# A change to a kernel

A Trainium2 kernel in raw Bass. Each change is traced through the code before it is run; then its result is given, and at the end why.

## The inputs

From the reference program:

~~~python
D_MODEL = 1024
BATCH = 1
SEQ = 256
DEPTH = 2
ATTN_HEAD_DIM = 64
ATTN_HEADS = D_MODEL // (2 * ATTN_HEAD_DIM)
ATTN_WIDTH = ATTN_HEADS * 2 * ATTN_HEAD_DIM
Q_BLOCK = 128
NUM_BUCKETS = 32
MAX_EXACT = NUM_BUCKETS // 2
MAX_DISTANCE = 128
SSD_D_INNER = 2 * D_MODEL
SSD_HEAD_DIM = 64
SSD_HEADS = SSD_D_INNER // SSD_HEAD_DIM
SSD_GROUPS = 4
SSD_D_STATE = 128
SSD_CONV = 4
SSD_CHUNK = 128
SSD_CONV_DIM = SSD_D_INNER + 2 * SSD_GROUPS * SSD_D_STATE
SSD_IN_DIM = 2 * SSD_D_INNER + 2 * SSD_GROUPS * SSD_D_STATE + SSD_HEADS
FFN_DIM = D_MODEL * 7 // 2
N_EXPERTS = 8
TOP_K = 2
NORM_EPS = 1e-6
kernel_name = "hybrid_diffattn_ssd_moe"
_drawn_inputs = setup_inputs
def setup_inputs(seed: int = 0) -> dict:
    key = jax.random.key(seed)
    ks = iter(jax.random.split(key, 40))
    n_even = (DEPTH + 1) // 2
    n_odd = DEPTH // 2
    def nrm(shape, scale):
        return jax.random.normal(next(ks), shape, jnp.float32) * scale
    def gain(shape):
        return 1.0 + nrm(shape, 0.02)
    dt0 = jnp.exp(jax.random.uniform(next(ks), (n_odd, SSD_HEADS), jnp.float32)
                  * (math.log(0.1) - math.log(0.001)) + math.log(0.001))
    dt_bias = dt0 + jnp.log(-jnp.expm1(-dt0))
    a_log = jnp.log(jax.random.uniform(next(ks), (n_odd, SSD_HEADS), jnp.float32, minval=1.0, maxval=16.0))
    return {
        "x": nrm((BATCH, SEQ, D_MODEL), 1.0),
        "rel_bias": nrm((NUM_BUCKETS, ATTN_HEADS), 0.5),
        "norm_mix": gain((DEPTH, D_MODEL)),
        "norm_ffn": gain((DEPTH, D_MODEL)),
        "attn_w_in": nrm((n_even, D_MODEL, 3 * ATTN_WIDTH), D_MODEL ** -0.5),
        "attn_q_gain": gain((n_even, ATTN_HEAD_DIM)),
        "attn_k_gain": gain((n_even, ATTN_HEAD_DIM)),
        "attn_lambda": nrm((n_even, 4, ATTN_HEAD_DIM), 0.1),
        "attn_subln": gain((n_even, 2 * ATTN_HEAD_DIM)),
        "attn_w_out": nrm((n_even, ATTN_WIDTH, D_MODEL), ATTN_WIDTH ** -0.5),
        "ffn_w_gate": nrm((n_even, D_MODEL, FFN_DIM), D_MODEL ** -0.5),
        "ffn_w_up": nrm((n_even, D_MODEL, FFN_DIM), D_MODEL ** -0.5),
        "ffn_w_down": nrm((n_even, FFN_DIM, D_MODEL), FFN_DIM ** -0.5),
        "ssd_w_in": nrm((n_odd, D_MODEL, SSD_IN_DIM), D_MODEL ** -0.5),
        "ssd_conv_w": nrm((n_odd, SSD_CONV, SSD_CONV_DIM), SSD_CONV ** -0.5),
        "ssd_conv_b": nrm((n_odd, SSD_CONV_DIM), 0.02),
        "ssd_dt_bias": dt_bias,
        "ssd_a_log": a_log,
        "ssd_d": gain((n_odd, SSD_HEADS)),
        "ssd_norm": gain((n_odd, SSD_D_INNER)),
        "ssd_w_out": nrm((n_odd, SSD_D_INNER, D_MODEL), SSD_D_INNER ** -0.5),
        "moe_router": nrm((n_odd, D_MODEL, N_EXPERTS), D_MODEL ** -0.5),
        "moe_w_gate": nrm((n_odd, N_EXPERTS, D_MODEL, FFN_DIM), D_MODEL ** -0.5),
        "moe_w_up": nrm((n_odd, N_EXPERTS, D_MODEL, FFN_DIM), D_MODEL ** -0.5),
        "moe_w_down": nrm((n_odd, N_EXPERTS, FFN_DIM, D_MODEL), FFN_DIM ** -0.5),
    }
def setup_inputs(seed=0):
    import zlib
    import numpy as np
    out = dict(_drawn_inputs(seed))
    spreads = {}
    factors = {}
    for name, (base, spread) in spreads.items():
        noise = np.random.default_rng([zlib.crc32(name.encode()), seed]).standard_normal(out[name].shape)
        drawn = base * np.exp(spread * noise) if base else spread * noise
        out[name] = __import__('jax').numpy.asarray(drawn.astype(out[name].dtype))
    for name, factor in factors.items():
        out[name] = (out[name] * factor).astype(out[name].dtype)
    return out
~~~

## The kernel

This version passes the check below. Parts that the changes do not touch are left out, as marked.

~~~python
import math
from contextlib import ExitStack
import numpy as np
import concourse.bass as bass
from concourse import mybir
F32 = mybir.dt.float32
F32R = mybir.dt.float32r
I32 = mybir.dt.int32
ALU = mybir.AluOpType
ACT = mybir.ActivationFunctionType
AX_X = mybir.AxisListType.X
P = 128
D = 1024
KD = D // P
T = 256
TT = T // P
HEADS = 8
HD = 64
# ... lines 19 to 21 left out
GROUPS = 4
NSTATE = 128
SH = 32
HPG = SH // GROUPS
E = 8
SLOTS = 96
# ... lines 28 to 36 left out
QUARTER = 1024
SLOT = 4096
# ... lines 39 to 45 stand in the diff
NCONST = _at
NORM_MIX, NORM_FFN, CONV_B, SSD_NORM, SUBLN, Q_GAIN, K_GAIN = 0, 16, 32, 56, 72, 73, 74
ROWS_B = 75
NDIST = 2 * P + P - 1
def constants():
    c = np.zeros((P, NCONST), np.float32)
    i = np.arange(P)
    def put(name, v):
        a, b = CONSTS[name]
        c[:, a:b] = v
    put("ident", np.eye(P))
    put("anti", np.eye(P)[::-1])
    put("mean_d", 1.0 / D)
    put("mean_hd", (i[:, None] // HD == i[None, :] // HD) / HD)
# ... lines 60 to 65 stand in the diff
    put("rank_of", (E - np.arange(E))[None, :])
    put("eps", EPS)
# ... lines 68 to 84 left out
class Chain:
    def __init__(self, eng, sem):
        self.eng, self.sem, self.n = eng, sem, 0
    def link(self, ins):
        self.n += 1
        ins.then_inc(self.sem, 1)
        self.eng.wait_ge(self.sem, self.n)
class Banks:
# ... lines 93 to 95 left out
        self.at = {}
    def plan(self, name, bank, tile=None):
        self.at[name] = (bank, self.count[bank], self.fulls[bank], tile)
        self.count[bank] += 1
        self.fulls[bank] += tile is None
    def claim(self, pe, name):
        b, k = self.at[name][:2]
        if k:
            pe.wait_ge(self.free[b], k)
    def finish(self, ins, name):
        assert self.at[name][3] is None
        ins.then_inc(self.full[self.at[name][0]], 1)
    def ready(self, eng, name):
        b, _, k, tile = self.at[name]
        if tile:
            self.tile_end(eng, tile)
        else:
            eng.wait_ge(self.full[b], k + 1)
    def release(self, ins, name):
        ins.then_inc(self.free[self.at[name][0]], 1)
    def released(self, eng, name):
        b, k = self.at[name][:2]
        eng.wait_ge(self.free[b], k + 1)
# ... lines 119 to 154 left out
def hybrid_trunk(nc, x, rel_bias, norm_mix, norm_ffn, attn_w_in, attn_q_gain, attn_k_gain, attn_lambda,
# ... lines 156 to 165 left out
    with ExitStack() as ctx:
        def sb(name, shape, dt=F32):
            return ctx.enter_context(nc.sbuf_tensor(name, shape, dt))
        def sem(name):
            return ctx.enter_context(nc.semaphore(name))
        cst = sb("cst", [P, NCONST])
# ... lines 172 to 175 left out
        small = sb("small", [P, 64])
# ... lines 177 to 182 left out
        def act_parts(at, *shape):
            names = " ".join("abcd"[:len(shape)])
# ... lines 185 to 190 stand in the diff
        ehidT_full = act_parts(4096, 2, 2, 4, P)
        hTg, ehidT = hTg_full[:, :, :, 0:SLOTS], ehidT_full[:, :, :, :, 0:SLOTS]
        HEAD = KD * T
        SLOT_AT = 3 * HEAD
# ... lines 195 to 201 left out
        def carve(spec, region, at, end):
            got = []
            for shape in spec:
                n = int(np.prod(shape))
                v = region[:, at:at + n]
                if len(shape) > 1:
                    names = " ".join("abc"[:len(shape)])
                    v = v.rearrange(f"p ({names}) -> p {names}", **{"abc"[i]: s for i, s in enumerate(shape)})
                got.append(v)
                at += n
            assert at <= end, (at, end)
            return got
        LAYER = (mem, HEAD, SLOT_AT + 3 * SLOT)
        qT, kT, V, oT, bias, A, L, lam_in, st, sqb, rq = carve(
            [(HEADS, T), (HEADS, T), (TT, D), (HEADS, T), (HEADS, T), (2, 384), (2, 2 * 384), (4 * HD,), (2, 16),
# ... lines 217 to 225 stand in the diff
        AT = slot_mem(3)[:, 0:HEADS * 384].rearrange("p (h n) -> p h n", h=HEADS)
        onehot, ubias = tables[0:BUCKETS + 1, 0:NDIST], tables[0:HEADS, 384:384 + NDIST]
# ... lines 228 to 254 left out
        def C(name, n=P):
            a, b = CONSTS[name]
            return cst[0:n, a:b]
        bank = [ctx.enter_context(nc.psum_tensor(f"bank{b}", [P, 512], F32)) for b in range(8)]
# ... lines 259 to 264 left out
        B = Banks(full, free, dense_tile_end)
        DENSE_NORM = {("attn_out", 1): 1, ("ffn_down", NC_F - 1): 2}
        CONV_TILES = [("ssd_b", 0), ("ssd_c", 0)] + [("ssd_x", t) for t in range(4)]
        CORE_AT = {("ssd_x", 3): 0, ("ssd_z", 0): 1, ("ssd_z", 1): 2, ("ssd_z", 2): 3}
# ... lines 269 to 273 left out
        for at in range(28):
# ... lines 275 to 299 left out
        for b in range(4):
            B.plan(("ffn_acc", b), b, ("ffn_down", NC_F - 1) if b == 3 else None)
# ... lines 302 to 321 stand in the diff
        XNAT_BANK = {0: 5, 2: 6, 1: 7, 3: 0}
        B.plan("logits", 4)
# ... lines 324 to 361 left out
        dve_step, act_step = sem("dve_step"), sem("act_step")
# ... lines 363 to 375 left out
        h_ready = sem("h_ready")
        qk_sq, qk_rstd = sem("qk_sq"), sem("qk_rstd")
# ... lines 378 to 389 stand in the diff
        list_ready, this_ready = sem("list_ready"), sem("this_ready")
# ... lines 391 to 427 left out
        def _(sp):
            sp.dma_start(xin[:, :, :], x[0].rearrange("(a p) n -> p a n", p=P)).then_inc(in_x, 16)
            for q in range(4):
                sp.dma_start(quarter(view("attn_q", DENSE_SLOT[0]), q), quarter(SOURCE["attn_q"](0), q))\
                    .then_inc(in_first[q], 16)
                if q == 1:
                    sp.dma_start(cst[:, P:NCONST], const[:, P:NCONST]).then_inc(in_const, 16)
            for src, part, r0, c0 in (
# ... lines 436 to 443 left out
                sp.dma_start(rows[r0:r0 + n, part, c0:c0 + wd], src).then_inc(in_rows, 16)
            sp.dma_start(small[0:SH, 16:17], ssd_d[0].rearrange("(n a) -> n a", a=1)).then_inc(in_misc, 16)
            sp.dma_start(relb[0:BUCKETS, :], rel_bias).then_inc(in_misc, 16)
            sp.dma_start(onehot[:, :], hot).then_inc(in_misc, 16)
            sp.dma_start(lam_in, attn_lambda.rearrange("o a d -> o (a d)").broadcast_to([P, 4 * HD])).then_inc(in_lam, 16)
# ... lines 449 to 455 left out
            def job_tiles(e, job, first):
                for m, (kind, c) in enumerate(ET):
# ... lines 458 to 462 left out
                    elif slot < 3:
                        sp.wait_ge(y_ready, GROUPS)
# ... lines 465 to 477 left out
        def _(pool):
# ... lines 479 to 486 left out
            pool.dma_start(alog[:, 0, :], ssd_a_log[0:1, :].broadcast_to([P, SH])).then_inc(in_dt, 16)
            pool.dma_start(alog[:, 1, :], ssd_dt_bias[0:1, :].broadcast_to([P, SH])).then_inc(in_dt, 16)
# ... lines 489 to 497 left out
            for c in range(NC_F):
                for hf in range(2):
                    pool.wait_ge(gate_silu_done, 2 * c + hf + 1)
# ... lines 501 to 521 stand in the diff
            pool.wait_ge(token_rate, 1)
            pool.dma_start(gain_row, norm_ffn[1:2, :].broadcast_to([P, D])).then_inc(in_gain_row, 16)
# ... lines 524 to 557 left out
        def _(pe):
            def mm(o, lhsT, rhs, start, stop, shared=False):
                return nc.tensor.matmul(o, lhsT, rhs, start=start, stop=stop, skip_group_check=shared)
# ... lines 561 to 570 left out
            ones = sqT.rearrange("p k t -> p (k t)")
# ... lines 572 to 576 left out
            B.finish(nc.tensor.transpose(bank[2][:, 0:16], rows[0:16, 1, :], cst[0:16, 0:16]), "mix")
# ... lines 578 to 598 left out
            def project(tile, banks, q, fresh=None):
                if fresh and q == 0:
                    keep_busy(banks[0], 2)
                if fresh == 0 and q == 0:
                    keep_busy(banks[0], 3, 512, xin[:, 0, :])
                if fresh is not None:
                    pe.wait_ge(h_lo, 4 * fresh + q + 1)
                for j in range(2):
                    w = parts(tile, q, j)
                    k = 2 * q + j
                    for m in range(4):
                        last = three(bank[banks[m // 2]][:, (m % 2) * T:(m % 2 + 1) * T],
                                     [p[:, m * P:(m + 1) * P] for p in w], [h2[:, part, k, :] for part in range(2)],
                                     k == 0 and m % 2 == 0, k == KD - 1 and m % 2 == 1)
                last.then_inc(w_used, 1)
# ... lines 614 to 727 left out
            def step_products():
# ... lines 729 to 732 left out
                for tt in range(TT):
                    for k in range(KD):
                        last = mm(bank[1][:, tt * P:(tt + 1) * P], xT[:, k, tt * P:(tt + 1) * P],
                                  wdt[:, k, :].unsqueeze(1).broadcast_to([P, P // SH, SH]), k == 0, k == KD - 1)
                B.finish(last, "dt")
# ... lines 738 to 746 stand in the diff
                    B.claim(pe, ("xn", g, c))
                    for b in range(4):
                        last = nc.tensor.transpose(bank[B.at["xn", g, c][0]][:, b * P:(b + 1) * P],
                                                   xsT[:, 4 * g + b, c * P:(c + 1) * P], C("ident"))
# ... lines 751 to 760 stand in the diff
                    B.claim(pe, ("conv", 2 * t + hf))
                for q in range(4):
# ... lines 763 to 768 left out
                    project(tile, banks, q, 2 if t == 0 else None)
            for tile, g in CORE_AT.items():
# ... lines 771 to 815 stand in the diff
                        B.claim(pe, ("y_ms", g + 1))
# ... lines 817 to 946 left out
        def _(act):
# ... lines 948 to 951 left out
            def logs_and_exps():
                nc.scalar.preload_act_table_set("natural_log_exp_and_others")
# ... lines 954 to 993 left out
            def attention(at):
# ... lines 995 to 1003 left out
                if at in QK_MEAN_AT:
                    for hf in range(2):
# ... lines 1006 to 1011 left out
                        fn(rq[:, hf, :], rq[:, hf, :], ACT.Exp, scale=-0.5).then_inc(qk_rstd, 1)
# ... lines 1013 to 1016 left out
                if at in SCORES_AT:
                    h = SCORES_AT[at]
                    act.wait_ge(logit_ready, h + 1)
                    for m in range(2):
                        for qb in range(2):
                            a, n = m * 384 + qb * P, P + qb * P
                            j = 2 * m + qb
                            last = fn(L[:, h % 2, a:a + n], L[:, h % 2, a:a + n], ACT.Exp,
                                      bias=st[:, h % 2, 4 + j:5 + j], accum_out=st[:, h % 2, 8 + j:9 + j])
                    last.then_inc(p_ready, 1)
                if at in VALUES_AT:
                    b = VALUES_AT[at]
                    B.ready(act, ("o", b))
                    fn(qT[:, 2 * b:2 * b + 2, :], bank[VALUES_BANK[b]][:, :], ACT.Square).then_inc(o_sq, 1)
# ... lines 1031 to 1035 left out
                if at in O_MEAN_AT:
# ... lines 1037 to 1040 left out
                    fn(qT[:, 2 * b:2 * b + 2, :], qT[:, 2 * b:2 * b + 2, :], ACT.Exp, scale=-0.5).then_inc(o_rstd, 1)
            def silu_gate(c):
                for hf in range(2):
                    B.released(act, ("g", c, hf))
                    fn(sg[:, 2 * (c % 2) + hf, :], sg[:, 2 * (c % 2) + hf, :], ACT.Silu).then_inc(gate_silu_done, 1)
# ... lines 1046 to 1051 left out
            def conv_first_tap(t, halves):
                for i in halves:
                    B.released(act, ("conv", i))
                    if i >= 2:
                        act.wait_ge(conv_out, i - 1)
                    for j in range(2):
                        blk = conv_block(i) + j
                        last = fn(cvb[:, i % 2, j * T:(j + 1) * T], xr[:, i % 4, j * T:(j + 1) * T], ACT.Identity,
                                  bias=colB[:, CONV_B + blk:CONV_B + blk + 1], scale=colA[:, 72 + blk:73 + blk])
                    last.then_inc(conv_first, 1)
            def conv_silu(k):
                act.wait_ge(taps_done, k + 1)
                dest = BT if k < 2 else CT if k < 4 else xsT
                at = 2 * k - (0 if k < 2 else 4 if k < 4 else 8)
                fn(dest[:, at:at + 2, :], cvb[:, k % 2, :], ACT.Silu).then_inc(conv_out, 1)
            def ssd_decays():
                act.wait_ge(in_dt, 48)
                fn(alog[:, 0, :], alog[:, 0, :], ACT.Exp).then_inc(a_exp, 1)
# ... lines 1070 to 1091 stand in the diff
                        B.released(act, ("z", g, hf))
                    fn(zr[:, 4 * g:4 * g + 4, :], zr[:, 4 * g:4 * g + 4, :], ACT.Silu).then_inc(z_silu, 1)
            def gated_squares(groups):
                for g in groups:
                    act.wait_ge(gated, g + 1)
                    fn(zr[:, 4 * g:4 * g + 4, :], xsT[:, 4 * g:4 * g + 4, :], ACT.Square).then_inc(y_sq, 1)
            def y_rms(g):
                B.ready(act, ("y_ms", g))
                if g >= 2:
                    act.wait_ge(y_ready, g - 1)
                B.release(fn(rg[:, g % 2, :], bank[4 + g][:, 0:T], ACT.Ln, bias=C("eps")), ("y_ms", g))
                B.released(act, ("y_ms", g))
                fn(rg[:, g % 2, :], rg[:, g % 2, :], ACT.Exp, scale=-0.5).then_inc(y_rstd, 1)
            def y_hi(g):
                act.wait_ge(y_ready, g + 1)
                if g in (1, 2):
                    dense_tile_end(act, ("ssd_z", 3))
# ... lines 1109 to 1125 left out
            for n, (kind, t) in enumerate(DT):
# ... lines 1127 to 1139 left out
                if before == ("ffn_gate", 1):
                    hidden_hi(0)
# ... lines 1142 to 1162 stand in the diff
                    logs_and_exps()
                if before == ("ssd_z", 2):
# ... lines 1165 to 1179 left out
                    squares(1)
                if before == ("ffn_down", NC_F - 1):
# ... lines 1182 to 1187 stand in the diff
                    gated_squares([2])
                    nc.scalar.preload_act_table(ACT.Silu)
# ... lines 1190 to 1208 left out
                    silu_gate(0)
                if (kind, t) == ("ssd_c", 0):
# ... lines 1211 to 1216 stand in the diff
                if n == 0:
                    act.wait_ge(lam_dot, 2)
                    fn(small[:, 22:24], small[:, 20:22], ACT.Exp).then_inc(lam_exp, 1)
                if (kind, t) == ("ffn_down", NC_F - 2):
# ... lines 1221 to 1235 stand in the diff
                    gated_squares([3])
                    logs_and_exps()
            def router_turns():
# ... lines 1239 to 1248 left out
                fn(cj[:, :, JOBS + 1], squared, ACT.Exp, scale=-0.5).then_inc(token_rate, 1)
            def gathered_first():
                for half in range(2):
                    gather_ready(act, half, 0)
                    for q in range(4):
                        d = 4 * half + q
                        last = fn(hTg[:, 0, d, :], bank[1 + 2 * half][:, q * SLOTS:(q + 1) * SLOTS], ACT.Identity,
                                  scale=colB[:, NORM_FFN + KD + d:NORM_FFN + KD + d + 1])
                    last.then_inc(hg_hi, 1)
            def second_weight():
                act.wait_ge(top_diff, 1)
                fn(tw[:, 1, 0:TT], tw[:, 0, 0:TT], ACT.Exp).then_inc(top_exp, 1)
# ... lines 1261 to 1267 left out
            def copy_result(job, halves=(0, 1)):
# ... lines 1269 to 1271 left out
                for half in halves:
                    fn(ynat[0:SLOTS, half * 512:(half + 1) * 512], bank[4 + half][0:SLOTS, :], ACT.Identity,
                       scale=this_weight).then_inc(y_ready_e, 1)
            def job_body(job, first=False):
# ... lines 1276 to 1294 left out
                def hidden_hi(c):
                    job_ready(act, ("hidT", c), job)
                    nc.scalar.copy(ehidT[:, c % 2, 0, :, :], bank[6][:, 0:4 * SLOTS].rearrange("p (k n) -> p k n", k=4)).then_inc(hid_hi, 1)
# ... lines 1298 to 1323 left out
        def _(dve):
# ... lines 1325 to 1421 left out
            def attention(at):
# ... lines 1423 to 1442 left out
                if at in RAW_SCALE_AT:
                    t = RAW_SCALE_AT[at]
                    dve.wait_ge(rstd_ready, 1)
                    for hf in range(2):
# ... lines 1447 to 1449 left out
                        src = two(bank[2 * (t % 2) + hf][:, :])
                        rate = rstd[:, 0:T].unsqueeze(1).broadcast_to([P, 2, T])
                        if t % 2 == 0:
                            src, rate = (v.rearrange("p a (b t) -> p a b t", b=TT) for v in (src, rate))
# ... lines 1454 to 1462 left out
                if at in O_SCALE_AT:
# ... lines 1464 to 1469 left out
                    tt_(place[:, 1], oT[:, pair, :], place[:, 0].bitcast(F32), ALU.subtract).then_inc(o_lo, 1)
# ... lines 1471 to 1486 left out
            def step_sizes():
# ... lines 1488 to 1495 left out
                stt(out=dta[:, :, :], in0=dtv[:, :, :], scalar=-1.0, in1=dtv[:, :, :], op0=ALU.mult,
                    op1=ALU.max).then_inc(sp_abs, 1)
            def decays():
# ... lines 1499 to 1513 stand in the diff
                if i >= 4:
                    dve.wait_ge(taps_done, i - 3)
                B.release(per_token(two(xr[:, i % 4, :]), two(bank[B.at["conv", i][0]][:, :])), ("conv", i))
            def conv_taps(i):
                dve.wait_ge(conv_first, i + 1)
                for tap in range(3):
                    sh = 3 - tap
                    for j in range(2):
                        blk = conv_block(i) + j
                        o = cvb[:, i % 2, j * T + sh:(j + 1) * T]
                        last = stt(out=o, in0=xr[:, i % 4, j * T:(j + 1) * T - sh],
                                   scalar=colA[:, 24 * tap + blk:24 * tap + blk + 1], in1=o, op0=ALU.mult, op1=ALU.add)
                    if tap < 2:
                        link(last)
                last.then_inc(taps_done, 1)
            def core_inputs(g):
                for c in range(TT):
# ... lines 1531 to 1533 left out
                    B.release(tt_(xd[:, g % 2, c * 512:(c + 1) * 512].rearrange("p (h d) -> p h d", d=HD),
                                  bank[B.at["xn", g, c][0]][:, :].rearrange("p (h d) -> p h d", d=HD),
                                  dtv[:, c, g * HPG:(g + 1) * HPG].unsqueeze(2).broadcast_to([P, HPG, HD]), ALU.mult),
# ... lines 1537 to 1570 stand in the diff
                    for j in range(2):
                        blk = 4 * g + 2 * half + j
                        last = stt(out=xsT[:, blk, :], in0=xsT[:, blk, :], scalar=dcol[:, blk:blk + 1],
                                   in1=bank[1 + half][:, j * T:(j + 1) * T], op0=ALU.mult, op1=ALU.add)
                    B.release(last, ("y", g, half))
# ... lines 1576 to 1587 left out
            def sum_gated(groups):
                for g in groups:
                    dve.wait_ge(y_sq, g + 1)
                    link(tt_(zr[:, 4 * g:4 * g + 2, :], zr[:, 4 * g:4 * g + 2, :], zr[:, 4 * g + 2:4 * g + 4, :], ALU.add))
                    tt_(zr[:, 4 * g, :], zr[:, 4 * g, :], zr[:, 4 * g + 1, :], ALU.add).then_inc(y_sum, 1)
# ... lines 1593 to 1611 left out
            for n, (kind, t) in enumerate(DT):
# ... lines 1613 to 1638 left out
                if before[0] == "ffn_down" and before[1] < NC_F - 2:
# ... lines 1640 to 1647 stand in the diff
                    conv_scale(2 * i + 1)
                if (kind, t) in CORE_AT:
# ... lines 1650 to 1655 stand in the diff
                    raw_lo(DENSE_NORM[before], 2)
# ... lines 1657 to 1660 left out
                if n == 0:
                    raw_lo(0, 3)
# ... lines 1663 to 1674 stand in the diff
                    ssd_norm(2)
# ... lines 1676 to 1699 left out
                if (kind, t) == ("ssd_c", 0):
                    conv_scale(0)
# ... lines 1702 to 1707 stand in the diff
                if n in SPLIT_LAST:
# ... lines 1709 to 1717 left out
                if (kind, t) == ("ssd_c", 0):
                    decays()
                    conv_taps(1)
# ... lines 1721 to 1731 stand in the diff
                    conv_taps(10)
                if before == ("ssd_z", 1):
# ... lines 1734 to 1738 left out
            def first_lo(q):
# ... lines 1740 to 1743 left out
                tt_(lo, quarter(w, q), hi.bitcast(F32), ALU.subtract).then_inc(w_lo, 1)
# ... lines 1745 to 1767 left out
            ts_(oh[:, 2, :], above, 2.0, None, ALU.is_lt).then_inc(sel_ready, 1)
# ... lines 1769 to 1792 left out
            def pass_places():
# ... lines 1794 to 1796 left out
                V_.tensor_copy(flag[:, 1:2], flag[:, 0:1]).then_inc(flag_ready, 1)
# ... lines 1798 to 1960 left out
~~~

## The check

Each version is built for the chip and then run in the instruction-level simulator with its race detector on. The run must end, and the outputs must be finite and agree with the reference within bounds. A version can fail by a data race, a semaphore race, a deadlock, NaN or inf, wrong values, a read of memory that it has not written, or a refusal by the build. The simulator fills memory that was never written with NaN and refuses most reads of bytes that still belong to an earlier tile.

## Change 1, to the kernel above

~~~diff
--- before.py
+++ after.py
@@ -39,7 +39,7 @@
 CONSTS = {}
 _at = 0
 for _name, _n in (("ident", 128), ("anti", 128), ("mean_d", 128), ("mean_hd", 128), ("mean_v", 128),
-                  ("mean_g", 128), ("upto", 128), ("before", 128), ("ones", 128), ("slot_no", SLOTS),
+                  ("mean_g", 128), ("before", 128), ("upto", 128), ("ones", 128), ("upto_again", 128), ("slot_no", SLOTS),
                   ("rank_of", E), ("eps", 1), ("one", 1), ("odd_even", 128), ("pair_of", 16), ("token", 2)):
     CONSTS[_name] = (_at, _at + _n)
     _at += _n
@@ -60,6 +60,7 @@
     put("mean_v", 1.0 / P)
     put("mean_g", 1.0 / (DI // GROUPS))
     put("upto", i[:, None] <= i[None, :])
+    put("upto_again", i[:, None] <= i[None, :])
     put("before", i[:, None] < i[None, :])
     put("ones", 1.0)
     put("slot_no", np.arange(SLOTS)[None, :])
@@ -185,6 +186,8 @@
             at += SPLITS * 2 * QUARTER
             return split_mem[:, at:at + int(np.prod(shape))].rearrange(
                 f"p ({names}) -> p {names}", **{"abcd"[i]: n for i, n in enumerate(shape)})
+        spread_mem = sb("spread_mem", [2 * SH, T + SH], F32R)
+        acsT, pick = spread_mem[:, 0:T], spread_mem[:, T:T + SH]
         h2 = act_parts(0, 2, KD, T)
         in2 = [act_parts(at, 2, 4, T) for at in (4096, 0, 2048)]
         hTg_full = act_parts(2048, 2, KD, P)
@@ -217,9 +220,9 @@
              (2, 512), (2, 512)], *LAYER)
         hid, sg = carve([(2, 4 * T), (4, 512)], *LAYER)
         hid = hid.rearrange("p b (f t) -> p b f t", f=4)
-        (xsT, BT, CT, xd, xw, Bn, cbm, stS, dec, eC, cvb, wdt, dtv, dta, da, acs, w0, alog, rg) = carve(
-            [(16, T), (4, T), (4, T), (2, 2 * 512), (2, 512), (2, P), (2, 2 * P), (2, 512), (4, 512), (2, 512),
-             (2, 512), (KD, SH), (TT, SH), (TT, SH), (TT, SH), (TT, SH), (SH,), (2, SH), (2, T)], *LAYER)
+        (xsT, BT, CT, xd, cbm, mix, cvb, wdt, dtv, dta, da, minus_acs, alog, rg) = carve(
+            [(16, T), (4, T), (4, T), (2, 2 * 512), (2, T + P), (HPG, T + P), (2, 512), (KD, SH), (TT, SH), (TT, SH),
+             (TT, 2 * SH), (TT, SH), (2, SH), (2, T)], *LAYER)
         zr = slot_mem(3).rearrange("p (b t) -> p b t", b=16)
         xr = slot_mem(3)[:, 2048:4096].rearrange("p (b n) -> p b n", b=4)
         xin = slot_mem(3)[:, 0:TT * D].rearrange("p (a b) -> p a b", a=TT)
@@ -302,20 +305,25 @@
         B.plan(("ms", 2), 0), B.plan("dt", 1), B.plan("acs", 2)
         for i in range(10):
             B.plan(("conv", i), 4 + i % 4, CONV_TILES[i // 2])
+        CORE_BANKS = [(0, 3), (4, 5), (0, 3), (4, 5)]
         for g in range(GROUPS):
-            B.plan(("xn", g, 0), 7), B.plan(("cb", g), 6), B.plan(("xn", g, 1), 4 if g else 1)
+            B.plan(("xn", g, 0), 7), B.plan(("cb", g), 6), B.plan(("xn", g, 1), 1)
+            for hf in range(2):
+                if g:
+                    B.plan(("z", g - 1, hf), CORE_BANKS[g][hf], ("ssd_z", g - 1))
+                else:
+                    B.plan(("conv", 10 + hf), CORE_BANKS[g][hf], CONV_TILES[5])
             if g:
-                B.plan(("z", g - 1, 0), 0, ("ssd_z", g - 1)), B.plan(("z", g - 1, 1), 3, ("ssd_z", g - 1))
-            else:
-                B.plan(("conv", 10), 0, CONV_TILES[5]), B.plan(("conv", 11), 3, CONV_TILES[5])
-            B.plan(("state", g), 1)
+                for half in range(2):
+                    B.plan(("y", g - 1, half), 1 + half)
             for half in range(2):
-                for c in range(TT):
-                    B.plan(("ab", g, half, c), 4 + 2 * half + c)
-            for half in range(2):
-                B.plan(("y", g, half), 1 + half)
+                for i in range(2):
+                    B.plan(("ab", g, half, i), 7 - i)
+        B.plan(("y_ms", 0), 0)
         B.plan(("z", 3, 0), 6, ("ssd_z", 3)), B.plan(("z", 3, 1), 7, ("ssd_z", 3))
-        for g in range(GROUPS):
+        for half in range(2):
+            B.plan(("y", 3, half), 1 + half)
+        for g in range(1, GROUPS):
             B.plan(("y_ms", g), 4 + g)
         for b in range(4):
             B.plan(("ssd_acc", b), b, ("ssd_out", 3) if b == 3 else None)
@@ -378,12 +386,10 @@
         lam_dot, lam_exp, lam_ready = sem("lam_dot"), sem("lam_exp"), sem("lam_ready")
         logit_ready, p_ready, attn_ready = sem("logit_ready"), sem("p_ready"), sem("attn_ready")
         o_sq, o_rstd, o_ready, o_hi, o_lo = sem("o_sq"), sem("o_rstd"), sem("o_ready"), sem("o_hi"), sem("o_lo")
-        sp_abs, sp_ln, a_exp, da_ready, w0_arg, w0_ready = (sem(n) for n in (
-            "sp_abs", "sp_ln", "a_exp", "da_ready", "w0_arg", "w0_ready"))
+        sp_abs, sp_ln, a_exp, da_ready, acs_hi = (sem(n) for n in (
+            "sp_abs", "sp_ln", "a_exp", "da_ready", "acs_hi"))
         conv_first, conv_out = sem("conv_first"), sem("conv_out")
-        xw_ready, arg1_ready, dec_ready, m_ready, ce_ready = (sem(n) for n in (
-            "xw_ready", "arg1_ready", "dec_ready", "m_ready", "ce_ready"))
-        cbm_ready = sem("cbm_ready")
+        m_ready = sem("m_ready")
         z_silu, gated, y_sq, y_sum, y_rstd, y_ready = (sem(n) for n in ("z_silu", "gated", "y_sq", "y_sum", "y_rstd", "y_ready"))
         top_diff, top_exp, sel_ready, flag_ready = (sem(n) for n in ("top_diff", "top_exp", "sel_ready", "flag_ready"))
         place_ready = sem("place_ready")
@@ -501,21 +507,6 @@
                     s_ = sg[:, 2 * (c % 2) + hf, :].rearrange("p (a t) -> p a t", a=2)
                     nc.gpsimd.tensor_tensor(s_, s_, rstd[:, 0:T].unsqueeze(1).broadcast_to([P, 2, T]),
                                             ALU.mult).then_inc(gate_scaled, 1)
-            pool.wait_ge(w0_ready, 1)
-            for g in range(GROUPS):
-                B.released(pool, ("xn", g, 0))
-                if g >= 2:
-                    B.ready(pool, ("state", g - 2))
-                nc.gpsimd.tensor_tensor(xw[:, g % 2, :].rearrange("p (h d) -> p h d", d=HD),
-                                        xd[:, g % 2, 0:512].rearrange("p (h d) -> p h d", d=HD),
-                                        w0[:, g * HPG:(g + 1) * HPG].unsqueeze(2).broadcast_to([P, HPG, HD]),
-                                        ALU.mult).then_inc(xw_ready, 1)
-                for half in range(2):
-                    B.released(pool, ("ab", g, half, 1))
-                    nc.gpsimd.tensor_tensor(eC[:, half, :].rearrange("p (h l) -> p h l", l=P),
-                                            eC[:, half, :].rearrange("p (h l) -> p h l", l=P),
-                                            CT[:, g, P:T].unsqueeze(1).broadcast_to([P, 4, P]),
-                                            ALU.mult).then_inc(ce_ready, 1)
             for i in XNAT_BANK:
                 B.released(pool, ("xnat", i))
             pool.dma_start(out[0].rearrange("(a p) n -> p a n", p=P), xnat[:, :, :]).then_inc(summed, 16)
@@ -738,9 +729,13 @@
             def decay_products():
                 B.claim(pe, "acs")
                 pe.wait_ge(da_ready, 1)
-                for c in range(TT):
-                    mm(bank[2][:, c * SH:(c + 1) * SH], C("upto"), da[:, c, :], True, True)
-                B.finish(mm(bank[2][:, 64:64 + SH], C("ones"), da[:, 0, :], True, True), "acs")
+                columns, by_head = bank[2][:, 0:TT * SH], bank[2][0:2 * SH, TT * SH:TT * SH + T]
+                mm(columns[:, 0:SH], C("upto"), da[:, 0, 0:SH], True, True)
+                mm(columns[:, SH:2 * SH], C("upto"), da[:, 1, 0:SH], True, False)
+                mm(columns[:, SH:2 * SH], C("ones"), da[:, 0, 0:SH], False, True)
+                upto_ones = cst[:, CONSTS["upto"][0]:CONSTS["ones"][1]]
+                mm(by_head, da[:, 0, :], upto_ones, True, False)
+                B.finish(mm(by_head[:, P:T], da[:, 1, :], C("upto"), False, True), "acs")
             def group_inputs(g):
                 pe.wait_ge(conv_out, 4 + 2 * g + 2)
                 for c in range(TT):
@@ -751,10 +746,28 @@
                     B.finish(last, ("xn", g, c))
                     if c == 0:
                         B.claim(pe, ("cb", g))
-                        for cc in range(TT):
-                            mm(bank[6][:, cc * P:(cc + 1) * P], BT[:, g, cc * P:(cc + 1) * P],
-                               CT[:, g, cc * P:(cc + 1) * P], True, True)
-                        B.finish(nc.tensor.transpose(bank[6][:, T:T + P], BT[:, g, 0:P], C("ident")), ("cb", g))
+                        mm(bank[6][:, 0:T], BT[:, g, 0:P], CT[:, g, :], True, True)
+                        B.finish(mm(bank[6][:, T:T + P], BT[:, g, P:T], CT[:, g, P:T], True, True), ("cb", g))
+            def spread(g, half):
+                B.released(pe, "acs")
+                for i in range(2):
+                    B.claim(pe, ("ab", g, half, i))
+                    for j in range(2):
+                        h = g * HPG + 4 * half + 2 * i + j
+                        last = mm(bank[7 - i][:, j * T:(j + 1) * T], pick[:, h:h + 1].broadcast_to([2 * SH, P]),
+                                  acsT, True, True)
+                    B.finish(last, ("ab", g, half, i))
+            def group_output(g):
+                for half in range(2):
+                    B.claim(pe, ("y", g, half))
+                    pe.wait_ge(m_ready, 2 * g + half + 1)
+                    for q in range(4):
+                        o = bank[1 + half][HD * (q % 2):HD * (q % 2 + 1), (q // 2) * T:(q // 2 + 1) * T]
+                        h = 4 * half + q
+                        mm(o, xd[:, g % 2, h * HD:(h + 1) * HD], mix[:, h, 0:T], True, False)
+                        last = mm(o[:, P:T], xd[:, g % 2, 512 + h * HD:512 + (h + 1) * HD], mix[:, h, T:T + P],
+                                  False, True)
+                    B.finish(last, ("y", g, half))
             for t, tile in enumerate(CONV_TILES[:-1]):
                 banks = (4 + (2 * t) % 4, 5 + (2 * t) % 4)
                 for hf in range(2):
@@ -771,45 +784,23 @@
                 group_inputs(g)
                 for hf in range(2):
                     B.claim(pe, ("z", g - 1, hf) if g else ("conv", 10 + hf))
-                for q in range(2):
-                    project(tile, (0, 3), q)
-                B.claim(pe, ("state", g))
-                B.released(pe, ("cb", g))
-                pe.wait_ge(xw_ready, g + 1)
-                B.finish(mm(bank[1][:, :], Bn[:, g % 2, :], xw[:, g % 2, :], True, True), ("state", g))
-                for half in range(2):
-                    for c in range(TT):
-                        B.claim(pe, ("ab", g, half, c))
-                        for q in range(4):
-                            h = g * HPG + 4 * half + q
-                            last = mm(bank[4 + 2 * half + c][:, q * P:(q + 1) * P],
-                                      da[:, c, h:h + 1].broadcast_to([P, P]), C("upto"), True, True)
-                        B.finish(last, ("ab", g, half, c))
-                for q in range(2, 4):
-                    project(tile, (0, 3), q)
-                B.released(pe, ("xn", g, 1))
-                B.released(pe, ("state", g))
-                for half in range(2):
-                    B.claim(pe, ("y", g, half))
-                    pe.wait_ge(m_ready, 4 * g + 2 * half + 2)
-                    pe.wait_ge(ce_ready, 2 * g + half + 1)
-                    for q in range(4):
-                        o = bank[1 + half][HD * (q % 2):HD * (q % 2 + 1), (q // 2) * T:(q // 2 + 1) * T]
-                        ch = (4 * half + q) * HD
-                        mm(o[:, 0:P], xd[:, g % 2, ch:ch + HD], dec[:, 2 * half, q * P:(q + 1) * P], True, True)
-                        mm(o[:, P:T], xd[:, g % 2, 512 + ch:512 + ch + HD], dec[:, 2 * half + 1, q * P:(q + 1) * P],
-                           True, False)
-                        last = mm(o[:, P:T], stS[:, g % 2, ch:ch + HD], eC[:, half, q * P:(q + 1) * P], False, True)
-                    B.finish(last, ("y", g, half))
+                for q in range(4):
+                    project(tile, CORE_BANKS[g], q)
+                    if q == 0 and g:
+                        group_output(g - 1)
+                    if q < 2:
+                        spread(g, q)
             B.claim(pe, ("y_ms", 0))
             pe.wait_ge(y_sq, 1)
             for b in range(4):
-                last = mm(bank[4][:, 0:T], C("mean_g"), zr[:, b, :], b == 0, b == 3)
+                last = mm(bank[0][:, 0:T], C("mean_g"), zr[:, b, :], b == 0, b == 3)
             B.finish(last, ("y_ms", 0))
             for hf in range(2):
                 B.claim(pe, ("z", 3, hf))
             for q in range(4):
                 project(("ssd_z", 3), (6, 7), q)
+                if q == 0:
+                    group_output(3)
             def mean_of_next_group(g):
                 def at(q):
                     if q == 0 and g < GROUPS - 1:
@@ -1070,22 +1061,24 @@
                 act.wait_ge(sp_abs, 1)
                 chain.link(fn(dta[:, :, :], dta[:, :, :], ACT.Exp, scale=-1.0))
                 fn(dta[:, :, :], dta[:, :, :], ACT.Ln, bias=C("one")).then_inc(sp_ln, 1)
-            def core(g):
-                B.ready(act, ("state", g))
-                if g >= 2:
-                    B.ready(act, ("y", g - 2, 1))
-                B.release(nc.scalar.copy(stS[:, g % 2, :], bank[1][:, :]), ("state", g))
-                for half in range(2):
-                    for c in range(TT):
-                        if c == 0:
-                            B.released(act, ("ab", g, half, 0))
-                        else:
-                            act.wait_ge(arg1_ready, 2 * g + half + 1)
-                        fn(dec[:, 2 * half + c, :], dec[:, 2 * half + c, :], ACT.Exp).then_inc(dec_ready, 1)
-                    B.ready(act, ("ab", g, half, 1))
-                    if g:
-                        B.ready(act, ("y", g - 1, half))
-                    B.release(fn(eC[:, half, :], bank[4 + 2 * half + 1][:, :], ACT.Exp), ("ab", g, half, 1))
+            def decay_rows():
+                for i in range(2):
+                    nc.scalar.copy(pick[i * SH:(i + 1) * SH, :], cst[i * SH:(i + 1) * SH, i * SH:(i + 1) * SH])
+                B.ready(act, "acs")
+                nc.scalar.copy(acsT, bank[2][0:2 * SH, TT * SH:TT * SH + T]).then_inc(acs_hi, 1)
+            def core(g, half):
+                B.released(act, "acs")
+                if g:
+                    B.ready(act, ("y", g - 1, 1))
+                for i in range(2):
+                    B.ready(act, ("ab", g, half, i))
+                    for j in range(2):
+                        h = 4 * half + 2 * i + j
+                        src = bank[7 - i][:, j * T:(j + 1) * T]
+                        fn(mix[:, h, 0:T], src, ACT.Exp, bias=minus_acs[:, 0, g * HPG + h:g * HPG + h + 1])
+                        last = fn(mix[:, h, T:T + P], src[:, P:T], ACT.Exp,
+                                  bias=minus_acs[:, 1, g * HPG + h:g * HPG + h + 1])
+                    B.release(last, ("ab", g, half, i))
             def gate_silu(groups):
                 for g in groups:
                     for hf in range(2):
@@ -1142,21 +1135,14 @@
                 if before[0] == "ffn_down" and before[1] < NC_F - 2:
                     hidden_hi(before[1] + 1)
                 if before == ("ssd_c", 0):
-                    act.wait_ge(w0_arg, 1)
-                    fn(w0, w0, ACT.Exp).then_inc(w0_ready, 1)
+                    decay_rows()
                     conv_silu(0)
-                if before in CONV_TILES:
+                if before in CONV_TILES[1:-1]:
                     i = CONV_TILES.index(before)
-                    if i:
-                        if i == 5:
-                            nc.scalar.preload_act_table(ACT.Silu)
-                        conv_silu(2 * i - 1)
-                        conv_first_tap(i, (2 * i, 2 * i + 1))
-                        if i == 5:
-                            logs_and_exps()
-                if before == ("ssd_z", 0):
-                    nc.scalar.preload_act_table(ACT.Silu)
-                    conv_silu(10)
+                    conv_silu(2 * i - 1)
+                    conv_first_tap(i, (2 * i, 2 * i + 1))
+                if before == ("ssd_x", 3):
+                    conv_first_tap(5, (10,))
                 if before == ("ssd_z", 1):
                     nc.scalar.preload_act_table(ACT.Silu)
                     gate_silu([0, 1])
@@ -1182,6 +1168,16 @@
                     raw_hi(2, 2)
                     raw_hi(2, 3)
                     squares(2)
+                if before == ("ssd_x", 3):
+                    nc.scalar.preload_act_table(ACT.Silu)
+                    conv_silu(9)
+                    conv_first_tap(5, (11,))
+                    logs_and_exps()
+                if before == ("ssd_z", 0):
+                    nc.scalar.preload_act_table(ACT.Silu)
+                    conv_silu(10)
+                    conv_silu(11)
+                    logs_and_exps()
                 if before == ("ssd_z", 2):
                     gated_squares([1])
                 if before == ("ssd_z", 3):
@@ -1211,6 +1207,11 @@
                     logs_and_exps()
                     token_rms(2, T + TT)
                     conv_first_tap(0, (0, 1))
+                if (kind, t) == ("ssd_x", 3):
+                    conv_silu(8)
+                    logs_and_exps()
+                if (kind, t) in CORE_AT:
+                    core(CORE_AT[kind, t], 0)
                 attention(4 * n + 2)
                 split(n + 1, 1)
                 attention(4 * n + 3)
@@ -1221,15 +1222,10 @@
                     hidden_hi(NC_F - 1)
                 if (kind, t) == ("ssd_c", 0):
                     ssd_decays()
-                if before in CONV_TILES[1:-1]:
+                if before in CONV_TILES[1:-2]:
                     conv_silu(2 * CONV_TILES.index(before))
-                if (kind, t) == ("ssd_x", 3):
-                    logs_and_exps()
-                if before == ("ssd_z", 0):
-                    conv_silu(11)
-                    logs_and_exps()
                 if (kind, t) in CORE_AT:
-                    core(CORE_AT[kind, t])
+                    core(CORE_AT[kind, t], 1)
                 if before == ("ssd_z", 1):
                     gated_squares([0])
                 if before == ("ssd_z", 3):
@@ -1499,15 +1495,17 @@
                 dve.wait_ge(sp_ln, 1)
                 link(stt(out=dtv[:, :, :], in0=dtv[:, :, :], scalar=0.0, in1=dta[:, :, :], op0=ALU.max, op1=ALU.add))
                 dve.wait_ge(a_exp, 1)
-                stt(out=da[:, :, :], in0=dtv[:, :, :], scalar=-1.0,
-                    in1=alog[:, 0, :].unsqueeze(1).broadcast_to([P, TT, SH]), op0=ALU.mult,
-                    op1=ALU.mult).then_inc(da_ready, 1)
+                for c in range(TT):
+                    last = stt(out=da[:, c, :].rearrange("p (i h) -> p i h", i=2),
+                               in0=dtv[:, c, :].unsqueeze(1).broadcast_to([P, 2, SH]), scalar=-1.0,
+                               in1=alog[:, 0, :].unsqueeze(1).broadcast_to([P, 2, SH]), op0=ALU.mult, op1=ALU.mult)
+                last.then_inc(da_ready, 1)
             def decay_sums():
                 B.ready(dve, "acs")
-                link(V_.tensor_copy(acs[:, :, :], bank[2][:, 0:TT * SH].rearrange("p (c h) -> p c h", c=TT)))
-                link(tt_(w0, bank[2][:, 64:64 + SH], acs[:, 0, :], ALU.subtract))
-                B.release(V_.tensor_copy(small[:, 30:31], small[:, 24:25]), "acs")
-                V_.tensor_copy(small[:, 31:32], small[:, 24:25]).then_inc(w0_arg, 1)
+                link(ts_(minus_acs[:, :, :], bank[2][:, 0:TT * SH].rearrange("p (c h) -> p c h", c=TT), -1.0, None, ALU.mult))
+                dve.wait_ge(acs_hi, 1)
+                B.release(tt_(acsT[SH:2 * SH, :], bank[2][SH:2 * SH, TT * SH:TT * SH + T],
+                              acsT[SH:2 * SH, :].bitcast(F32), ALU.subtract), "acs")
             def conv_scale(i):
                 dve.wait_ge(rstd_ready, 3)
                 B.ready(dve, ("conv", i))
@@ -1537,34 +1535,14 @@
                               ("xn", g, c))
                     if c == 0:
                         B.ready(dve, ("cb", g))
-                        if g >= 2:
-                            B.ready(dve, ("state", g - 2))
-                        tt_(cbm[:, g % 2, :].rearrange("p (c l) -> p c l", l=P),
-                            bank[6][:, 0:T].rearrange("p (c l) -> p c l", l=P),
-                            C("upto").unsqueeze(1).broadcast_to([P, TT, P]), ALU.mult).then_inc(cbm_ready, 1)
-                        B.release(V_.tensor_copy(Bn[:, g % 2, :], bank[6][:, T:T + P]), ("cb", g))
-            def core(g):
-                for half in range(2):
-                    for c in range(TT):
-                        B.ready(dve, ("ab", g, half, c))
-                        if g and c == 0:
-                            B.ready(dve, ("y", g - 1, half))
-                        for q in range(4):
-                            h = g * HPG + 4 * half + q
-                            last = ts_(dec[:, 2 * half + c, q * P:(q + 1) * P],
-                                       bank[4 + 2 * half + c][:, q * P:(q + 1) * P], acs[:, c, h:h + 1], 0.0,
-                                       ALU.subtract, ALU.min)
-                        if c == 0:
-                            B.release(last, ("ab", g, half, 0))
-                        else:
-                            last.then_inc(arg1_ready, 1)
-                dve.wait_ge(cbm_ready, g + 1)
-                for half in range(2):
-                    for c in range(TT):
-                        dve.wait_ge(dec_ready, 4 * g + 2 * half + c + 1)
-                        o = dec[:, 2 * half + c, :].rearrange("p (h l) -> p h l", l=P)
-                        tt_(o, o, cbm[:, g % 2, c * P:(c + 1) * P].unsqueeze(1).broadcast_to([P, 4, P]),
-                            ALU.mult).then_inc(m_ready, 1)
+                        B.release(tt_(cbm[:, g % 2, :], bank[6][:, 0:T + P],
+                                      cst[:, CONSTS["upto"][0]:CONSTS["upto_again"][1]], ALU.mult), ("cb", g))
+            def core(g, half):
+                for i in range(2):
+                    B.released(dve, ("ab", g, half, i))
+                o = mix[:, 4 * half:4 * half + 4, :]
+                stt(out=o, in0=o, scalar=1.0, in1=cbm[:, g % 2, :].unsqueeze(1).broadcast_to([P, 4, T + P]),
+                    op0=ALU.min, op1=ALU.mult).then_inc(m_ready, 1)
             def skip(g):
                 for half in range(2):
                     B.ready(dve, ("y", g, half))
@@ -1640,8 +1618,6 @@
                     hidden_lo(before[1] + 1)
                 if before == ("ssd_z", 3):
                     scale_z(3)
-                if before in CORE_AT:
-                    skip(CORE_AT[before])
                 if before in CONV_TILES[1:-1]:
                     i = CONV_TILES.index(before)
                     conv_scale(2 * i)
@@ -1650,6 +1626,10 @@
                     core_inputs(CORE_AT[kind, t])
                 if before in CONV_TILES[1:-1]:
                     conv_taps(2 * i)
+                if before == ("ssd_x", 3):
+                    conv_taps(9)
+                if before == ("ssd_z", 0):
+                    conv_taps(11)
                 if before == ("ssd_out", 0):
                     sum_gated([3])
                 if before in (("attn_out", 1), ("ffn_down", NC_F - 1)):
@@ -1663,12 +1643,12 @@
                     sum_squares(0)
                 if before in (("attn_out", 1), ("ffn_down", NC_F - 1)):
                     raw_lo(DENSE_NORM[before], 3)
-                if before == ("ssd_z", 0):
-                    conv_taps(11)
                 if before == ("ssd_z", 1):
                     gate([0])
                 if before == ("ssd_z", 2):
                     ssd_norm(0)
+                if before in CORE_AT:
+                    skip(CORE_AT[before])
                 if before == ("ssd_z", 3):
                     ssd_norm(1)
                 if before == ("ssd_out", 0):
@@ -1702,6 +1682,8 @@
                     conv_scale(1)
                     conv_taps(0)
                     step_sizes()
+                if (kind, t) in CORE_AT:
+                    core(CORE_AT[kind, t], 0)
                 if n not in SPLIT_LAST:
                     attention(4 * n + 2)
                 scores(4 * n + 3)
@@ -1721,11 +1703,10 @@
                 if before in CONV_TILES[1:-2]:
                     conv_taps(2 * CONV_TILES.index(before) + 1)
                 if (kind, t) in CORE_AT:
-                    core(CORE_AT[kind, t])
+                    core(CORE_AT[kind, t], 1)
                 if (kind, t) == ("ssd_x", 3):
                     conv_scale(10)
                     conv_scale(11)
-                    conv_taps(9)
                 if kind == "ssd_z" and t < 3:
                     scale_z(t)
                 if before == ("ssd_x", 3):
~~~

### Trace

1. The diff in order.
   - `CONSTS` becomes `before, upto, ones, upto_again`, with 128 extra columns in `cst`.
   - `spread_mem` [64, 288] F32R gives `acsT` and `pick`.
   - The SSD carve drops `xw`, `Bn`, `stS`, `dec`, `eC`, `w0` and `acs`. It adds `mix` and `minus_acs`, and widens `cbm` and `da`.
   - The plan moves z/conv onto banks (0,3)/(4,5), `ab` onto 7/6, `xn` 1 onto bank 1 and `y_ms` 0 onto bank 0.
   - Semaphores `w0_*`, `xw_ready`, `arg1_ready`, `dec_ready`, `ce_ready` and `cbm_ready` go. `acs_hi` comes.
   - The Pool loop goes.
   - PE: new `decay_products`, `group_inputs`, `spread` and `group_output`.
   - ACT: `decay_rows` and `core(g, half)`; conv and SiLU calls move.
   - DVE: doubled `da`, new `decay_sums`, `cbm` and `core(g, half)`; skip and taps move.

2. Constants and masks. `cst[upto : ones end]` is 256 columns and `upto..upto_again` is 384, matching `T + P`. For chunk 0 the mask is upto then ones; for chunk 1 it is upto. `cb` computes B0·C over 256 columns and B1·C1 over 128, in the same order. These agree.

3. `decay_products`. Columns 0:64 of bank 2 hold cumulative sums; the second chunk adds `ones`·da0 with start False directly after its own start. `by_head` is partitions 0:64, columns 64:320. Its start clears bits only, after the column groups finished, and the Trainium skill on PSUM says data survive a bit clear. The second matmul adds da1 to columns 128:256 of `by_head`. `da` is doubled, so rows 32:64 repeat rows 0:32. The values are right.

4. `pick` and `acsT`. ACT copies two 32×32 identity blocks, from partitions 0 and 32. It then rounds bank 2 into all 64 rows of `acsT`. DVE waits `acs_hi` and overwrites rows 32:64 with the residual. PE waits `B.released(pe, "acs")`, which follows both writers. A matmul over 64 rows adds hi and lo. No unwritten byte is read.

5. Who reads bank 2 after `acs`, and in what order? DVE runs `B.ready(dve, "acs")`, then `ts_(minus_acs..., bank[2][:, 0:TT * SH]...)` over 128 partitions. Only after that does it run `dve.wait_ge(acs_hi, 1)`. ACT runs `B.ready(act, "acs")`, then `nc.scalar.copy(acsT, bank[2][0:2 * SH, 64:320])`. Both waits are met by the same `full[2]` increment. The `link` on the DVE read increments a step semaphore for DVE's own wait, and `decay_rows` waits on nothing from DVE after `acs`. `acs_hi` orders only the later subtract behind ACT's copy.
   Could an earlier ACT wait supply the order? It would need an increment issued by DVE after `ts_`, but DVE next stops for `acs_hi`, which ACT increments after the copy. Apart from the link, nothing from DVE can lie between. The reverse order would need an ACT increment after the copy that DVE awaits before `ts_`; the only increment there is `acs_hi`, awaited after it.
   The two reads touch bank 2, quadrants 0 and 1, at disjoint columns. The Trainium skill on PSUM states that a ScalarE read with a VectorE read on one bank and quadrant collides, disjoint columns included. This is an unordered bank conflict. The old code had only DVE reading `acs`, and its second reader of an `ab` bank came behind `arg1_ready`.

6. `mix` hazards. `core(g, half)` on ACT waits y(g-1, 1), so the previous group's matmuls have read `mix`. DVE waits both `ab` releases, hence both final Exps. PE waits `m_ready` 2g+half+1: 1, 2 for g = 0; 5 and 6 for g = 2; 8 for the last half of g = 3. DVE increments once per half, eight in all. The counts agree.

7. Range. Chunk 0 for l < s has exponent acs[l] − acs[s], which is positive. The old `ts_` clamped at 0 before Exp; the new code takes `min` 1.0 after it. With dt near 0.1 and a near 16, 128 steps give about 200, and exp passes float32's top near 88. So `mix` can hold inf between ACT and DVE. The `min` makes it 1 and the mask makes it 0, so no inf reaches a matmul or an output; an intermediate check could object. This comes after the accesses of step 5.

8. Bank plan order. Bank 1 takes xn(g,1), then y(g-1,0); PE issues them so. Bank 6 takes cb, ab(g,0,1), ab(g,1,1), then z3; bank 7 takes xn(g,0), the two ab, then z3. Bank 0 takes conv 10, z(1,0), then `y_ms` 0.
   `y_rms(g)` prints `bank[4 + g][:, 0:T]`, and its line stands outside the diff. `mean_g` for g = 0 now goes to bank 0. `y_rms(0)` would therefore read bank 4, where z(2,0) last stood, rather than the mean. Is `y_rms` called with g = 0? The call sites are left out. `B.ready(act, ("y_ms", g))` with `y_ready` waits from g = 2 suggests g = 0 is included, and no other printed reader of `("y_ms", 0)` exists. So group 0 appears to be normalised by the mean square of nothing relevant: Ln of raw z data plus eps, giving wrong values or NaN for negative entries.

9. Correcting the weight of step 8. Bank 4's z(2) values are signed projections, so Ln of them gives NaN for about half the elements. That read may also be unordered with later work in bank 4. It happens at the end of the SSD layer, long after `acs`.

10. Conv order. SiLU 8 precedes `conv_first_tap(5, (10,))`, whose wait is `conv_out` 9; SiLU 9 precedes tap 11, which waits 10. DVE taps 9 precede SiLU 9. No cycle appears. Space falls in the carve, and `spread_mem` adds 1152 bytes and `cst` 512; the total cannot be formed.

11. Weighing. The unordered ACT and DVE reads of bank 2 hold on every schedule and come first. The `y_rms(0)` read of bank 4 is a second fault that would bring NaN later, and the inf in `mix` is a third doubt. The forecast is a failure, with the bank conflict met first; if the detector does not pair reads, NaN would follow from bank 4.

Verdict before the run: it fails with a data race (chance of passing: 4 in 100).

### Result

The version failed with a data race.

~~~text
PsumBankConflict: PSUM bank conflict (core 0): Activation READ(bank2) and the earlier DVE READ(bank2) both use PSUM bank 2, partitions 0-31, and nothing orders them: the earlier instruction is DVE instruction #386 and engine Activation is only synchronized with DVE instructions through #379.
Prior Instruction I-11126 : DVE TensorScalarPtr wait:S[full2]>=5 out=[dt.float32@mem_set+15616:[[34816, 128], [1, 64]]] in=[dt.float32@bank2_set:[[512, 128], [1, 64]], -1] op0=AluOpType.mult reverse0=False op1=AluOpType.bypass reverse1=False apply_transpose=False is_tensor_scalar_addr=False is_scalar_tensor_tensor=False is_tensor_tensor_scan=False negate_second_output=False  update:S[dve_step]++1
Current Instruction I-8881 : ACT TensorCopy wait:S[full2]>=5 out=[dt.float32r@spread_mem_set:[[288, 64], [1, 256]]] in=[dt.float32@bank2_set+64:[[512, 64], [1, 256]]]  update:S[acs_hi]++1
~~~

## Trying a fix

Step 5 found this: Activation's current read is the `acsT` copy, I-8881; the prior read is DVE's `minus_acs` scaling, I-11126, instruction #386, while Activation knows only through #379. Waiting for `acs_hi` first orders them. Step 8's stale `bank[4 + g]` is mended too.

~~~diff
--- before.py
+++ after.py
@@ -1093,5 +1093,5 @@
                 if g >= 2:
                     act.wait_ge(y_ready, g - 1)
-                B.release(fn(rg[:, g % 2, :], bank[4 + g][:, 0:T], ACT.Ln, bias=C("eps")), ("y_ms", g))
+                B.release(fn(rg[:, g % 2, :], bank[B.at["y_ms", g][0]][:, 0:T], ACT.Ln, bias=C("eps")), ("y_ms", g))
                 B.released(act, ("y_ms", g))
                 fn(rg[:, g % 2, :], rg[:, g % 2, :], ACT.Exp, scale=-0.5).then_inc(y_rstd, 1)
@@ -1503,6 +1503,6 @@
             def decay_sums():
                 B.ready(dve, "acs")
+                dve.wait_ge(acs_hi, 1)
                 link(ts_(minus_acs[:, :, :], bank[2][:, 0:TT * SH].rearrange("p (c h) -> p c h", c=TT), -1.0, None, ALU.mult))
-                dve.wait_ge(acs_hi, 1)
                 B.release(tt_(acsT[SH:2 * SH, :], bank[2][SH:2 * SH, TT * SH:TT * SH + T],
                               acsT[SH:2 * SH, :].bitcast(F32), ALU.subtract), "acs")
~~~

ACT's copy completes before either DVE read of bank 2 starts, and the release still follows both. DVE already waited for `acs_hi` with no signal to ACT before it but the link, so no new cycle arises. `y_rms(0)` now reads bank 0, where the mean stands. The risks left are infinity in `mix` before the clamp and orderings in left-out lines that the first conflict hid. A pass is somewhat more likely than not. Chance of passing: 66 in 100.

The patched version produced NaN or inf.

~~~text
NonfiniteError: dt.float32@bank6_set:[[512, 128], [1, 256]]_acted has 1230 nonfinite elements, 3.753662109375%
~~~

### A second try, on top of the first

The first fault is gone; the one that step 7 foresaw now shows. A 128 by 256 Activation read of bank 6 is `i` = 1, `j` = 0 in `core(g, half)`. The Ln of `("y_ms", 2)` has that shape too, but its mean is alike on all partitions, so its bad elements would come in multiples of 128, and 1230 is none. For l < s in chunk 0 the argument acs[l] − acs[s] is positive, and past about 88 Exp gives inf. The change dropped the old clamp before Exp for DVE's `min` after it. A repair must clamp first. Relu of acs[s] − acs[l], then Exp with scale −1.0, does that on Activation alone and needs no new handoff between engines; the bias becomes plus `acs`.

~~~diff
--- before.py
+++ after.py
@@ -221,5 +221,5 @@
         hid, sg = carve([(2, 4 * T), (4, 512)], *LAYER)
         hid = hid.rearrange("p b (f t) -> p b f t", f=4)
-        (xsT, BT, CT, xd, cbm, mix, cvb, wdt, dtv, dta, da, minus_acs, alog, rg) = carve(
+        (xsT, BT, CT, xd, cbm, mix, cvb, wdt, dtv, dta, da, acs, alog, rg) = carve(
             [(16, T), (4, T), (4, T), (2, 2 * 512), (2, T + P), (HPG, T + P), (2, 512), (KD, SH), (TT, SH), (TT, SH),
              (TT, 2 * SH), (TT, SH), (2, SH), (2, T)], *LAYER)
@@ -1076,8 +1076,10 @@
                         h = 4 * half + 2 * i + j
                         src = bank[7 - i][:, j * T:(j + 1) * T]
-                        fn(mix[:, h, 0:T], src, ACT.Exp, bias=minus_acs[:, 0, g * HPG + h:g * HPG + h + 1])
-                        last = fn(mix[:, h, T:T + P], src[:, P:T], ACT.Exp,
-                                  bias=minus_acs[:, 1, g * HPG + h:g * HPG + h + 1])
-                    B.release(last, ("ab", g, half, i))
+                        fn(mix[:, h, 0:T], src, ACT.Relu, scale=-1.0, bias=acs[:, 0, g * HPG + h:g * HPG + h + 1])
+                        last = fn(mix[:, h, T:T + P], src[:, P:T], ACT.Relu, scale=-1.0,
+                                  bias=acs[:, 1, g * HPG + h:g * HPG + h + 1])
+                    chain.link(last)
+                    o = mix[:, 4 * half + 2 * i:4 * half + 2 * i + 2, :]
+                    B.release(fn(o, o, ACT.Exp, scale=-1.0), ("ab", g, half, i))
             def gate_silu(groups):
                 for g in groups:
@@ -1504,5 +1506,5 @@
                 B.ready(dve, "acs")
                 dve.wait_ge(acs_hi, 1)
-                link(ts_(minus_acs[:, :, :], bank[2][:, 0:TT * SH].rearrange("p (c h) -> p c h", c=TT), -1.0, None, ALU.mult))
+                link(V_.tensor_copy(acs[:, :, :], bank[2][:, 0:TT * SH].rearrange("p (c h) -> p c h", c=TT)))
                 B.release(tt_(acsT[SH:2 * SH, :], bank[2][SH:2 * SH, TT * SH:TT * SH + T],
                               acsT[SH:2 * SH, :].bitcast(F32), ALU.subtract), "acs")
~~~

Relu makes every value at least zero, so Exp with scale −1.0 lies between 0 and 1, the same result as the later `min`. `chain.link` orders Relu before Exp, and the release stays on the last Exp, so every count on `free` holds. The Trainium skill on ScalarE activation puts relu in every table set. What remains is a refusal of Relu beside the preloaded set, or a later ordering fault in left-out lines that this one hid. Chance of passing: 77 in 100.

The patched version passed the check.

The pass confirms the combined patch in the simulator; the patched version was not run on a chip. It cures both faults that the runs showed: the two reads of bank 2 are ordered and Exp stays finite. The `y_rms` hunk was not tested alone, and its call with g = 0 is in left-out lines. The second try answers the check's demand for finite outputs: by the printed code, DVE's `min` had already turned each inf into 1 and the mask had made it 0 before any matmul read it. The patch gives up DVE's read beside ACT's copy. In `core(g, half)` four Relu instructions and a link now stand before one Exp over two heads, where four Exps stood. DVE's `min` is now redundant.

## Why change 1 failed

The deciding rule comes from the message and the Trainium skill on PSUM: two engines in one bank and quadrant must be ordered, even for two reads of disjoint columns. Before the change only DVE read `acs` in the printed lines.

The second rule is the check's own: an activation's output must be finite where it is produced. A later `min` and mask come too late for it. The old `ts_` took the minimum with 0 before Exp.

A chip is exposed to the first fault too: the skill measured `PSUM_COLLISION` and wrong data for a ScalarE read beside a VectorE read. Both wait for the same increment and neither for the other, so they can overlap (not run).

The trace in hindsight. Steps 5 and 7 decided it. Step 5 found the conflict that stopped the first run, and the 64 by 256 copy, quadrants 0 and 1, and `m_ready` reaching eight recount correctly. Step 7 found the inf in `mix` and said that an intermediate check could object, as the run after the first try did.

Step 11 expected NaN from bank 4 next, and that order is false: PE forms the mean of group 0 after every `spread`, and the later spreads claim banks that the earlier Exps release, so at least the Exps of groups 0 to 2 come before `y_rms(0)` can read, and step 7's inf can show there first. The first try mended that read together with bank 2, so no run shows what step 8's mismatch alone would do. The printed mismatch is real, since `y_ms` 0 is planned on bank 0 while `y_rms` read `bank[4 + g]`, but the call with g = 0 is left out. Step 9's NaN from Ln stays a guess (not run). Step 10 leans on left-out definitions of `before`.

To carry over. When a change gives one bank and quadrant of PSUM a second reading engine, check that one read is ordered after the other's completion, since a shared wait on the producer does not order two reads, even at disjoint columns. When it moves a clamp from before Exp to after it, check that Exp's own output stays finite.
